# A change to a kernel

A Trainium2 kernel in Tile. Each change is traced through the code before it is run; then its result is given, and at the end why.

## The inputs

From the reference program:

~~~python
D_MODEL = 1024
BATCH = 1
SEQ = 512
DEPTH = 2
N_MIXERS = 4
EPS = 1e-6
D_FF = 2816
REL_BUCKETS = 32
REL_MAX_DIST = 2048
REL_HEADS = 8
A_HEADS = 8
A_HEAD_DIM = D_MODEL // A_HEADS
IDX_HEADS = 8
IDX_DIM = 64
TOPK_MAX = 256
Q_BLOCK = 128
A_SPLITS = (D_MODEL, 2 * D_MODEL, 3 * D_MODEL,
            3 * D_MODEL + IDX_HEADS * IDX_DIM,
            3 * D_MODEL + IDX_HEADS * IDX_DIM + IDX_DIM)
A_IN = 3 * D_MODEL + IDX_HEADS * IDX_DIM + IDX_DIM + IDX_HEADS
B_CHUNK = 128
B_HALF = 3 * D_MODEL
B_GROUPS = 8
C_KERNEL = 31
D_PAIRS = ((128, 1), (512, 4), (2048, 16))
D_NGROUPS = len(D_PAIRS)
D_HEADS = 8
D_HEAD_DIM = 64
D_BLOCK = 128
D_SPAN = D_BLOCK * max(dil for _, dil in D_PAIRS)
D_IN = 3 * D_NGROUPS * D_HEADS * D_HEAD_DIM
D_OUT = D_HEADS * D_HEAD_DIM
kernel_name = "hybrid_interleaved_dsa_gmlp_conv_dilated"
_drawn_inputs = setup_inputs
def setup_inputs(seed: int = 0) -> dict:
    key = jax.random.key(seed)
    ks = jax.random.split(key, 32)
    nrm = lambda k, shape, s: jax.random.normal(k, shape, jnp.float32) * s
    nA, nB, nC, nD = n_uses(0), n_uses(1), n_uses(2), n_uses(3)
    D = D_MODEL
    return {
        "x": nrm(ks[0], (BATCH, SEQ, D), 1.0),
        "norm_g": 1.0 + nrm(ks[1], (DEPTH, 3, D), 0.05),
        "final_g": 1.0 + nrm(ks[2], (D,), 0.05),
        "ffn_w_in": nrm(ks[3], (DEPTH, 2, D, 2 * D_FF), D ** -0.5),
        "ffn_w_out": nrm(ks[4], (DEPTH, 2, D_FF, D), D_FF ** -0.5),
        "rel_table": nrm(ks[5], (REL_BUCKETS, REL_HEADS), 0.5),
        "a_w_in": nrm(ks[6], (nA, D, A_IN), D ** -0.5),
        "a_w_out": nrm(ks[7], (nA, D, D), D ** -0.5),
        "b_w_in": nrm(ks[8], (nB, D, 2 * B_HALF), D ** -0.5),
        "b_b_in": nrm(ks[9], (nB, 2 * B_HALF), 0.02),
        "b_ln_g": 1.0 + nrm(ks[10], (nB, B_HALF), 0.05),
        "b_ln_b": nrm(ks[11], (nB, B_HALF), 0.02),
        "b_w_sp": nrm(ks[12], (nB, B_GROUPS, B_CHUNK, B_CHUNK), B_CHUNK ** -0.5),
        "b_b_sp": 1.0 + nrm(ks[13], (nB, B_GROUPS, B_CHUNK), 0.05),
        "b_w_out": nrm(ks[14], (nB, B_HALF, D), B_HALF ** -0.5),
        "c_w_pw1": nrm(ks[15], (nC, D, 2 * D), D ** -0.5),
        "c_b_pw1": nrm(ks[16], (nC, 2 * D), 0.02),
        "c_w_dw": nrm(ks[17], (nC, C_KERNEL, D), C_KERNEL ** -0.5),
        "c_b_dw": nrm(ks[18], (nC, D), 0.02),
        "c_ln_g": 1.0 + nrm(ks[19], (nC, D), 0.05),
        "c_ln_b": nrm(ks[20], (nC, D), 0.02),
        "c_w_pw2": nrm(ks[21], (nC, D, D), D ** -0.5),
        "c_b_pw2": nrm(ks[22], (nC, D), 0.02),
        "d_w_in": nrm(ks[23], (nD, D, D_IN), D ** -0.5),
        "d_w_out": nrm(ks[24], (nD, D_OUT, D), D_OUT ** -0.5),
    }
def setup_inputs(seed=0):
    import zlib
    import numpy as np
    out = dict(_drawn_inputs(seed))
    spreads = {}
    factors = {'b_b_in': 3.843, 'b_ln_g': 3.371, 'b_ln_b': 8.0, 'b_b_sp': 3.186}
    for name, (base, spread) in spreads.items():
        noise = np.random.default_rng([zlib.crc32(name.encode()), seed]).standard_normal(out[name].shape)
        drawn = base * np.exp(spread * noise) if base else spread * noise
        out[name] = __import__('jax').numpy.asarray(drawn.astype(out[name].dtype))
    for name, factor in factors.items():
        out[name] = (out[name] * factor).astype(out[name].dtype)
    return out
~~~

## The kernel

This version passes the check below. Parts that the changes do not touch are left out, as marked.

~~~python
import itertools
import math
from contextlib import ExitStack
import numpy as np
import concourse.bass as bass
import concourse.tile as tile
from concourse import mybir
from concourse.masks import make_identity
from concourse._compat import with_exitstack
F32 = mybir.dt.float32
F32R = mybir.dt.float32r
I32 = mybir.dt.int32
AF = mybir.ActivationFunctionType
ALU = mybir.AluOpType
PSUM = bass.MemoryType.PSUM
P = 128
D = 1024
S = 512
KD = D // P
NT = S // P
DFF = 2816
EPS = 1e-6
HEADS = 8
IDX_HEADS = 8
IDX_DIM = 64
TOPK = 128
BUCKETS = 32
MAX_DIST = 2048
BH = 3072
NBH = BH // P
GROUPS = 8
GT = NBH // GROUPS
MAGIC = float(0x5F3759DF)
NOT_CAUSAL = -3.0e38
TAKEN = -3.3e38
MASKED = -3.0e38
LOAD = 8
HALF = S // 2
PLAIN = 4
CHUNKS = (2, 4, 3)
FFN_PLAN = "P" * 8 + "SS" + "P" * 8 + "SSSS" + "P" * 8 + "SSS" + "P" * 6
PLAN = FFN_PLAN + "P" * 37 + FFN_PLAN + FFN_PLAN + "P" * 72 + FFN_PLAN
LAST = 2 * CHUNKS[-1]
WARM = 24
N_LOADS = sum(4 if k == "S" else 1 for k in PLAN)
N_PIECES = N_LOADS * LOAD
TBW = 640
class WeightStream:
    RINGS = {"raw": 4, "r22": 2, "w": 3, "x": 2}
    FORMS = 7
# ... lines 51 to 64 left out
        self.raw, self.conv = {}, {}
# ... lines 66 to 68 left out
        self.current, self.at_unit, self.at = -1, -1, LOAD
# ... lines 70 to 74 left out
    def _free(self, ring, below):
        used, n = self.used[ring], self.RINGS[ring]
        return len(used) < n or used[-n] < below
    def _load_to(self, n, between=None):
        while self.loaded < min(n, N_LOADS):
# ... lines 80 to 83 left out
            if ring == "r22":
                t = self.spool.tile([P, LOAD * P], F32, tag="r22", bufs=2, name=f"raw{i}")
            else:
                t = self.pool.tile([P, LOAD * P], F32, tag="raw", bufs=4, name=f"raw{i}")
            self.used[ring].append(last)
            if between is None:
                self.nc.sync.dma_start(t, self.dram[i])
            else:
                half = LOAD // 2 * P
                self.nc.sync.dma_start(t[:, :half], self.dram[i, :, :half])
                between()
                self.nc.sync.dma_start(t[:, half:], self.dram[i, :, half:])
            self.raw[i] = t
            self.loaded += 1
    def _parts(self, u, ring):
        if ring is None:
            self.conv[u] = self.extra
            return self.extra
        pool = self.pool if ring == "w" else self.spool
        hi = pool.tile([P, LOAD * P], F32R, tag=ring + "hi", bufs=self.RINGS[ring], name=f"whi{u}")
        lo = pool.tile([P, LOAD * P], F32R, tag=ring + "lo", bufs=self.RINGS[ring], name=f"wlo{u}")
        self.used[ring].append(u)
        self.conv[u] = (hi, lo)
        return hi, lo
    def _split(self, src, hi, lo, s=slice(0, LOAD * P)):
        self.nc.scalar.activation(hi[:, s], src[:, s], AF.Copy)
        self.lo_engine.tensor_tensor(lo[:, s], src[:, s], hi[:, s].bitcast(F32), op=ALU.subtract)
    def start(self, between):
        self._load_to(1, between)
    def first_half(self):
        hi, lo = self._parts(0, "w")
        self._split(self.raw[0], hi, lo, slice(0, LOAD // 2 * P))
        self.converted = 1
    def _prepare(self, u):
# ... lines 118 to 131 left out
        if f in (1, 2):
            t = self.spool.tile([P, LOAD * P], F32, tag="wsum", bufs=2, name=f"wsum{u}")
# ... lines 134 to 169 left out
    def _next(self):
        if self.current < self.at_unit + 1:
            self.current = self.at_unit + 1
        u = self.at_unit = self.current
        if u and self.units[u][0] == "P":
            self._convert_to(u + 1 + min(4, u + 1))
        if self.converted <= u:
            self._convert_to(u + 1)
        assert self.converted > u
        return u
    def ahead(self):
        self.current = self.at_unit + 1
        self._convert_to(self.current + 5)
# ... lines 183 to 195 left out
    def form(self, f, specs):
        assert self.at == LOAD
        u = self._next()
        assert self.units[u][0] == "F" and self.units[u][2] == f
        if f == 0:
            self.specs += specs
        return self.conv[u]
    def background_until(self, done):
        while not done():
            self.background.pop(0)()
@with_exitstack
def tile_trunk(ctx: ExitStack, tc, specs_out, xT, wst, gT, gl, rel, onehot, bu, bv, lng, lnb, wspT, bsp, out):
    nc = tc.nc
    const = ctx.enter_context(tc.tile_pool(name="const", bufs=1))
    wpool = ctx.enter_context(tc.tile_pool(name="wpool", bufs=1))
    small = ctx.enter_context(tc.tile_pool(name="small", bufs=1))
    psum = ctx.enter_context(tc.tile_pool(name="psum", bufs=1, space=PSUM))
    dram = ctx.enter_context(tc.tile_pool(name="dram", bufs=1, space=bass.MemoryType.DRAM))
    ctx.enter_context(tc.manual_schedule())
    counter = [0]
    def uname(s):
        counter[0] += 1
        return f"{s}_{counter[0]}"
    def pad(pool, size):
        pool.tile([P, size // 4], F32, name=uname("pad"))
    W = WeightStream(nc, wpool, wst)
    mm = nc.tensor.matmul
    def bank(tag="acc"):
        return psum.tile([P, 512], F32, tag=tag, bufs=4, name=uname(tag))
    H = [const.tile([P, S], F32, name=f"h{j}") for j in range(KD)]
    pad(const, 480)
    XH = [const.tile([P, S], F32R, name=f"xh{j}") for j in range(KD)]
    XL = [const.tile([P, S], F32R, name=f"xl{j}") for j in range(KD)]
    pad(const, 32)
    pad(small, 64)
    g_sb = const.tile([P, 7, KD], F32, name="g_sb")
    nc.scalar.dma_start(g_sb, gT)
    W.start(lambda: nc.sync.dma_start(H[0], xT[0]))
    for j in range(1, KD):
        if j in (2, 4, 6):
            W._load_to(j // 2 + 1)
        nc.sync.dma_start(H[j], xT[j])
    ident = const.tile([P, P], F32, name="ident")
    make_identity(nc, ident)
    ones = const.tile([P, P], F32, name="ones")
    nc.vector.memset(ones, 1.0)
    ones_r = const.tile([P, P], F32R, name="ones_r")
# ... lines 243 to 246 left out
    def rsqrt(v, shape):
        i = small.tile(shape, I32, tag=f"s0_{shape[1]}", bufs=1, name=uname("nwi"))
        t = small.tile(shape, F32, tag=f"s1_{shape[1]}", bufs=1, name=uname("nwt"))
        y = small.tile(shape, F32, tag=f"nwy{shape[1]}", bufs=1, name=uname("nwy"))
        nc.vector.tensor_scalar(i, v.bitcast(I32), 1, None, op0=ALU.logical_shift_right)
        nc.vector.tensor_scalar(y.bitcast(I32), i, -1.0, MAGIC, op0=ALU.mult, op1=ALU.add)
        for _ in range(3):
            nc.vector.tensor_tensor(t, y, y, op=ALU.mult)
            nc.vector.scalar_tensor_tensor(t, t, -0.5, v, op0=ALU.mult, op1=ALU.mult)
            nc.vector.scalar_tensor_tensor(y, t, 1.5, y, op0=ALU.add, op1=ALU.mult)
        return y
    acc = [None]
    def weigh(j, norm):
        g = g_sb[:, norm, j:j + 1]
        nc.scalar.activation(XH[j], H[j], AF.Copy, scale=g)
        nc.vector.scalar_tensor_tensor(XL[j], H[j], g, XH[j].bitcast(F32), op0=ALU.mult, op1=ALU.subtract)
    def square(j, s=slice(0, S), adder=nc.vector):
        if j == 0:
            if s.start == 0:
                acc[0] = small.tile([P, S], F32, tag="acc", bufs=1, name=uname("sqacc"))
            nc.scalar.activation(acc[0][:, s], H[j][:, s], AF.Square)
        else:
            sq = small.tile([P, S], F32, tag="s0_512", bufs=1, name=uname("sq"))
            nc.scalar.activation(sq[:, s], H[j][:, s], AF.Square)
            adder.tensor_tensor(acc[0][:, s], acc[0][:, s], sq[:, s], op=ALU.add)
    behind_it = []
    def prepare(j, norm):
        g = g_sb[:, norm, j:j + 1]
        nc.scalar.activation(XH[j], H[j], AF.Copy, scale=g)
        if j == 0:
            acc[0] = small.tile([P, S], F32, tag="acc", bufs=1, name=uname("sqacc"))
            nc.scalar.activation(acc[0], H[j], AF.Square)
        else:
            sq = small.tile([P, S], F32, tag=f"s{j % 2}_512", bufs=1, name=uname("sq"))
            nc.scalar.activation(sq, H[j], AF.Square)
        def rest():
            nc.vector.scalar_tensor_tensor(XL[j], H[j], g, XH[j].bitcast(F32), op0=ALU.mult, op1=ALU.subtract)
            if j:
                nc.vector.tensor_tensor(acc[0], acc[0], sq, op=ALU.add)
        behind_it.append(rest)
        while len(behind_it) > (j < KD - 1):
            behind_it.pop(0)()
    def mul3(ps, w, x, first, last, **kw):
        (wh, wl), (xh, xl) = w, x
        mm(ps, wh, xh, start=first, stop=False, **kw)
        mm(ps, wh, xl, start=False, stop=False, **kw)
        mm(ps, wl, xh, start=False, stop=last, **kw)
    def x_parts(k):
        return XH[k], XL[k]
    def group(banks, cols, K, spec, parts=x_parts, hooks={}, stop=True):
        for k in range(K):
            for ps, c in zip(banks, cols):
                mul3(ps, W.take(spec(k, c)), parts(k), k == 0, stop and k == K - 1)
            if k in hooks:
                hooks[k]()
        if K in hooks:
            hooks[K]()
    def single(ps, c, K, spec, parts=x_parts):
        for k in range(K):
            mul3(ps, W.take(spec(k, c)), parts(k), k == 0, k == K - 1)
    def split(src, hi, lo):
        nc.scalar.activation(hi, src, AF.Copy)
        nc.vector.tensor_tensor(lo, src, hi.bitcast(F32), op=ALU.subtract)
    def parts_of_squares():
        ah = small.tile([P, S], F32R, tag="s0_512", bufs=1, name=uname("ah"))
        al = small.tile([P, S], F32R, tag="s1_512", bufs=1, name=uname("al"))
        split(acc[0], ah, al)
        return ah, al
    def scale_columns(ps, parts):
        for t in range(NT):
            for part in parts:
                mm(ps[:, 2 * t:2 * t + 2], part[:, t * P:(t + 1) * P], ones_r[:, :2], start=part is parts[0],
                   stop=part is parts[1])
        v = small.tile([P, NT], F32, tag="vcol", bufs=1, name=uname("vcol"))
        nc.vector.tensor_scalar(v, ps[:, :2 * NT].rearrange("p (t e) -> p t e", e=2)[:, :, 0], 1.0 / D, EPS,
                                op0=ALU.mult, op1=ALU.add)
        return rsqrt(v, [P, NT])
    def scale_rows(rc, ps, halves=True):
        for t in range(NT):
            mm(ps[:, t * P:(t + 1) * P], rc[:, t:t + 1].broadcast_to([P, P]), ident, start=True, stop=True)
        rb = small.tile([P, S], F32, tag="nwy512", bufs=1, name=uname("rb"))
        rh = small.tile([P, S], F32, tag="ms", bufs=1, name=uname("rh")) if halves else None
        nc.scalar.activation(rb, ps, AF.Copy)
        if halves:
            nc.scalar.activation(rh, ps, AF.Copy, scale=0.5)
        return rb, rh
    def norm_hooks(R, ps, k):
        def parts():
            R["sq"] = parts_of_squares()
        def columns():
            R["c"] = scale_columns(ps, R["sq"])
        def rows():
            R["b"], _ = scale_rows(R["c"], ps, False)
        return {k: parts, k + 1: columns, k + 2: rows}
    def ffn(layer, which, norm, finish, begin=None, hooks=None, aside=None, last=None, tags=("acc", "aux")):
        NJ = DFF // P
        KP = KD // 2
        tag_of = lambda i: tags[i % 2]
        n1, n2 = slice(0, HALF), slice(HALF, S)
        with tc.tile_pool(name=uname("ffn"), bufs=1) as fp:
            W.spool = fp
            pad(fp, 352 if begin else 448)
            TH = [fp.tile([P, 4, HALF], F32R, name=uname("th")) for _ in range(KP)]
            TL = [fp.tile([P, 4, HALF], F32R, name=uname("tl")) for _ in range(KP)]
            def gate_tile():
                return fp.tile([P, 2, S], F32, tag="gate", bufs=2, name=uname("gate"))
            def y_tiles():
                return (fp.tile([P, 2, S], F32R, tag="yh", bufs=4, name=uname("yh")),
                        fp.tile([P, 2, S], F32R, tag="yl", bufs=4, name=uname("yl")))
            spare = y_tiles()
            pad(fp, 256)
            if begin:
                begin(spare)
            def temp(name, width=S):
                return fp.tile([P, width], F32, tag=name, bufs=1, name=uname(name))
            def sums(kp):
                xg, t = [temp("m1"), temp("m5")], [temp("u2"), temp("u3")]
                for i in range(2):
                    k = 2 * kp + i
                    nc.scalar.activation(xg[i], H[k], AF.Copy, scale=g_sb[:, norm, k:k + 1])
                tt = nc.vector.tensor_tensor
                tt(t[0][:, n1], xg[0][:, n2], xg[0][:, n1], op=ALU.subtract)
                tt(t[0][:, n2], xg[1][:, n2], xg[0][:, n2], op=ALU.subtract)
                tt(t[1][:, n1], xg[1][:, n2], t[0][:, n1], op=ALU.subtract)
                tt(t[1][:, n2], xg[1][:, n1], t[1][:, n1], op=ALU.subtract)
                for i in range(2):
                    split(t[i], *(x[kp][:, 2 * i:2 * i + 2].rearrange("p a b -> p (a b)") for x in (TH, TL)))
            def right(f, kp):
                if f in (0, 3, 5):
                    k, s = ((2 * kp, n1), (2 * kp + 1, n1), (2 * kp + 1, n2))[(0, 3, 5).index(f)]
                    return XH[k][:, s], XL[k][:, s]
                i = {1: 0, 4: 1, 2: 2, 6: 3}[f]
                return TH[kp][:, i], TL[kp][:, i]
            def spec_in(k, c):
                return ("ffn_w_in", (layer, which), k * P, [(0, c * P, P)])
            def spec_pairs(pair):
                return [spec_in(2 * kp + odd, col + pair + p)
                        for odd, col in ((0, 0), (0, NJ), (1, NJ), (1, 0)) for p in range(2) for kp in range(KP)]
            R, Y, later = {}, [], []
            def as_y(g):
                yh, yl = y_tiles()
                flat = "p a b -> p (a b)"
                nc.scalar.activation(yh.rearrange(flat), g.rearrange(flat), AF.Copy)
                later.append(lambda: nc.vector.tensor_tensor(yl.rearrange(flat), g.rearrange(flat),
                                                             yh.rearrange(flat).bitcast(F32), op=ALU.subtract))
                Y.append((yh, yl))
            def step():
                for _ in range(min(1, len(later))):
                    later.pop(0)()
            def flush():
                while later:
                    later.pop(0)()
            def plain_pairs(banks, g):
                for i in range(2):
                    nc.vector.tensor_tensor(g[:, i], banks[2 * i], R["b"], op=ALU.mult)
                nc.scalar.activation(g, g, AF.Silu)
                def up():
                    for i in range(2):
                        nc.vector.tensor_tensor(g[:, i], g[:, i], banks[2 * i + 1], op=ALU.mult)
                later.append(up)
                later.append(lambda: as_y(g))
            def two_pairs(pair, tag, between=()):
                A, B, C = bank(tag), bank(tag), bank(tag)
                g = gate_tile()
                specs = spec_pairs(pair)
                copies = {}
                def product(f, ps, first, last, name=None):
                    wh, wl = W.form(f, specs)
                    for p in range(2):
                        for kp in range(KP):
                            s = slice((p * KP + kp) * P, (p * KP + kp + 1) * P)
                            mul3(ps[:, p * HALF:(p + 1) * HALF], (wh[:, s], wl[:, s]), right(f, kp),
                                 first and kp == 0 and p == 0, last and kp == KP - 1, skip_group_check=True)
                    if name:
                        copy(name, ps)
                    W.ahead()
                def copy(name, ps):
                    copies[name] = temp(name)
                    nc.scalar.activation(copies[name], ps, AF.Copy)
                def halves(x):
                    return x.rearrange("p (q n) -> p q n", n=HALF)
                between = list(between)
                def tick():
                    if between:
                        between.pop(0)()
                    step()
                product(0, A, True, True, "m1")
                tick()
                product(1, C, True, True, "m5")
                tick()
                product(2, A, False, True, "u2")
                tick()
                product(3, B, True, True)
                nc.vector.tensor_tensor(g[:, :, n1], halves(B), halves(copies["m1"]), op=ALU.add)
                tick()
                product(4, A, False, True, "u3")
                nc.vector.tensor_tensor(copies["u3"], copies["u3"], copies["m5"], op=ALU.add)
                tick()
                product(5, C, False, True)
                nc.vector.tensor_tensor(g[:, :, n2], halves(C), halves(copies["u2"]), op=ALU.add)
                nc.vector.tensor_tensor(g, g, R["b"].unsqueeze(1).broadcast_to([P, 2, S]), op=ALU.mult)
                tick()
                product(6, A, False, True)
                flush()
                def up():
                    nc.vector.tensor_tensor(g[:, :, n1], g[:, :, n1], halves(A), op=ALU.mult)
                    nc.vector.tensor_tensor(g[:, :, n2], g[:, :, n2], halves(copies["u3"]), op=ALU.mult)
                later.append(lambda: nc.scalar.activation(g, g, AF.Silu))
                later.append(up)
                later.append(lambda: as_y(g))
            def scale():
                R["ps"] = R.get("ps") or bank(tags[1])
                R["c"] = scale_columns(R["ps"], R["sq"])
            def spread():
                R["b"], R["h"] = scale_rows(R["c"], R["ps"])
            def hook(k):
                if hooks:
                    hooks[k]()
                elif k == 5:
                    scale()
                elif k == 7:
                    spread()
                elif k == 3:
                    R["sq"] = parts_of_squares()
                if k > 3 + (not hooks):
                    sums(k - 4 - (not hooks))
            banks = [bank(tags[0]) for _ in range(4)]
            group(banks, [0, NJ, 1, NJ + 1], KD, spec_in, hooks={k: lambda k=k: hook(k) for k in range(KD)})
            g = [gate_tile() for _ in range(2)]
            R["ps"] = R.get("ps") or bank(tags[1])
            rest = [bank(tags[1]) for _ in range(2)]
            if not hooks:
                plain_pairs(banks, g[0])
            single(rest[0], 2, KD, spec_in)
            if hooks:
                R["sq"] = parts_of_squares()
                scale()
            else:
                sums(3)
            step()
            single(rest[1], NJ + 2, KD, spec_in)
            if hooks:
                spread()
                plain_pairs(banks, g[0])
            step()
            rest.append(bank(tags[1]))
            single(rest[2], 3, KD, spec_in)
            step()
            rest.append(bank(tags[1]))
            single(rest[3], NJ + 3, KD, spec_in)
            flush()
            done, n_dp = 0, 0
            for ci, dps in enumerate(CHUNKS):
                p0 = done
                if ci:
                    Y.clear()
                done += 2 * dps
                if ci == 0:
                    done += PLAIN
                for i in range(dps):
                    pair = PLAIN + 2 * n_dp
                    between = ()
                    if n_dp == 0:
                        between = [lambda: plain_pairs(rest, g[1])]
                    if aside:
                        aside(n_dp)
                    if last and n_dp == sum(CHUNKS) - 1:
                        between = last[0](bank("acc"), gate_tile)
                    two_pairs(pair, tag_of(n_dp), between)
                    n_dp += 1
                flush()
                n_k = done - p0
                tag0 = tag_of(n_dp)
                tag1 = tag_of(n_dp + 1)
                def spec_out(k, c, p0=p0):
                    return ("ffn_w_out", (layer, which), (p0 + k) * P, [(0, c * P, P)])
                def y_parts(k, s=slice(0, S)):
                    return Y[k // 2][0][:, k % 2, s], Y[k // 2][1][:, k % 2, s]
                end = ci == len(CHUNKS) - 1
                if end and last:
                    W.extra = [x[0].rearrange("p a b -> p (a b)") for x in (TH, TL)]
                    last[1](n_k, spec_out, y_parts, R["c"], temp)
                    continue
                if end:
                    W.spool = None
                def add(j, ps):
                    t = gate_tile()[:, 0]
                    nc.vector.tensor_tensor(t, ps, R["h"], op=ALU.mult)
                    nc.vector.tensor_tensor(H[j], H[j], t, op=ALU.add)
                    if end:
                        finish(j)
                first = [bank(tag0) for _ in range(4)]
                group(first, range(4), n_k, spec_out, y_parts)
                for j in range(4):
                    add(j, first[j])
                for j in range(4, KD):
                    ps = bank(tag1)
                    single(ps, j, n_k, spec_out, y_parts)
                    add(j, ps)
    def load_table(oh_sb):
        rel_sb = bp.tile([BUCKETS, HEADS], F32, name="rel_sb")
        nc.gpsimd.dma_start(rel_sb, rel)
        nc.gpsimd.dma_start(oh_sb, onehot)
        return rel_sb, oh_sb
    def bias_rows(rel_sb, oh_sb, oh):
        rows = bp.tile([HEADS, TBW], F32, name="rows")
        rh = bp.tile([BUCKETS, HEADS], F32R, name="rh")
        rl = bp.tile([BUCKETS, HEADS], F32R, name="rl")
        nc.scalar.activation(oh, oh_sb, AF.Copy)
        split(rel_sb, rh, rl)
        for s in (slice(0, TBW // 2), slice(TBW // 2, TBW)):
            ps = bank("aux")
            mm(ps[:HEADS, :TBW // 2], rh, oh[:, s], start=True, stop=False)
            mm(ps[:HEADS, :TBW // 2], rl, oh[:, s], start=False, stop=True)
            nc.vector.tensor_copy(rows[:, s], ps[:HEADS, :TBW // 2])
        d = dram.tile([HEADS, TBW], F32, name="dist_rows")
        nc.gpsimd.dma_start(d, rows)
        return d, dram.tile([HEADS, P, TBW], F32, name="dist")
    def spread_bias(rows, d, h):
        nc.scalar.dma_start(d[h], bass.AP(tensor=rows.tensor, offset=rows.offset + h * TBW, ap=[[0, P], [1, TBW]]))
    def mixer_a(dist, next_norm):
        QI0 = 3 * D
        KI0 = QI0 + IDX_HEADS * IDX_DIM
        WI0 = KI0 + IDX_DIM
        def spec_a(k, c):
            if c == "kw":
                return ("a_w_in", (0,), k * P, [(0, KI0, IDX_DIM), (IDX_DIM, WI0, IDX_HEADS)])
            return ("a_w_in", (0,), k * P, [(0, c, P)])
        with ExitStack() as stack:
            ap = stack.enter_context(tc.tile_pool(name="mixa", bufs=1))
            V = [ap.tile([P, D], F32, name=f"v{t}") for t in range(NT)]
            score = {b: ap.tile([P, (b + 1) * P], F32, name=f"score{b}") for b in range(1, NT)}
            pad(ap, 288)
            rq = ap.tile([P, NT], F32, name="rq")
            caus = ap.tile([P, P], F32, name="caus")
            nc.gpsimd.memset(caus, 0.0)
            nc.gpsimd.affine_select(out=caus, in_=caus, compare_op=ALU.is_ge, fill=MASKED, base=0,
                                    pattern=[[-1, P]], channel_multiplier=1)
            mask = {0: caus}
            R = {}
            kw, ps = bank(), bank()
            pq = [bank("aux") for _ in range(4)]
            group([kw] + pq, ["kw"] + [QI0 + P * i for i in range(4)], KD, spec_a, hooks=norm_hooks(R, ps, 4))
            rb = R["b"]
            QK = {}
            def projections(heads, tag):
                for h in heads:
                    for which in range(2):
                        ps = bank(tag)
                        for k in range(KD):
                            mul3(ps, W.take(spec_a(k, which * D + h * P)), x_parts(k), k == 0, k == KD - 1)
                            yield
                        t = ap.tile([P, S], F32, tag="qk", bufs=12, name=uname("qk"))
# ... lines 600 to 604 left out
            def max8(b, m):
                m[0] = ap.tile([P, 8], F32, tag="m8", bufs=4, name=uname("m8"))
                nc.vector.max(m[0], score[b])
            def replace8(b, m):
                nc.vector.match_replace(out=score[b], in_to_replace=m[0], in_values=score[b], imm_value=TAKEN)
            def to_mask(b):
                nc.vector.tensor_scalar(score[b], score[b], (TAKEN + NOT_CAUSAL) / 2, MASKED,
                                        op0=ALU.is_gt, op1=ALU.mult)
                mask[b] = score[b]
            def top_k(b):
                m = [None]
                return [lambda: max8(b, m), lambda: replace8(b, m)] * (TOPK // 8) + [lambda: to_mask(b)]
            def interleave(a, b):
                pairs = [f for ab in zip(a, b) for f in ab]
                n = min(len(a), len(b))
                return pairs + a[n:] + b[n:]
            with tc.tile_pool(name="mixai", bufs=1) as ip:
                ki = ip.tile([P, S], F32, name="ki")
                kh = ip.tile([P, S], F32R, name="kh")
                kl = ip.tile([P, S], F32R, name="kl")
                wiT = ip.tile([IDX_DIM + IDX_HEADS, S], F32, name="wiT")
                wi = ip.tile([P, NT, IDX_HEADS], F32, name="wi")
# ... lines 627 to 634 left out
                for h in range(IDX_HEADS):
                    a, b = (lo, hi) if h % 2 == 0 else (hi, lo)
                    t = ip.tile([P, S], F32R, name=f"qs{h}")
# ... lines 638 to 655 left out
                def score_one(b, h):
# ... lines 657 to 662 left out
                    rl = ip.tile([P, S], F32, tag="rl", bufs=3, name=uname("rl"))
# ... lines 664 to 674 left out
                def v_half(c, tag):
                    banks = [bank(tag) for _ in range(NT)]
                    for k in range(KD):
                        wh, wl = W.take(*[spec_a(k, 2 * D + c * 512 + i * P) for i in range(4)])
                        for t in range(NT):
                            xh, xl = XH[k][:, t * P:(t + 1) * P], XL[k][:, t * P:(t + 1) * P]
                            mm(banks[t], xh, wh, start=k == 0, stop=False)
                            mm(banks[t], xl, wh, start=False, stop=False)
                            mm(banks[t], xh, wl, start=False, stop=k == KD - 1)
                        for _ in range(min(3, len(todo))):
                            score_one(*todo.pop(0))
                    for t in range(NT):
                        nc.scalar.activation(V[t][:, c * 512:(c + 1) * 512], banks[t], AF.Copy,
                                             scale=R["c"][:, t:t + 1])
                W.pops = 2
# ... lines 690 to 693 left out
            vp = stack.enter_context(tc.tile_pool(name="mixav", bufs=1))
            pad(vp, 352)
            O = {}
            first = []
            def spec_o(k, c):
                return ("a_w_out", (0,), k * P, [(0, c * P, P)])
            def out_first():
                first.extend(bank() for _ in range(4))
                for k in range(HEADS - 1):
                    while k not in O:
                        yield
                    for j in range(3):
                        mul3(first[j], W.take(spec_o(k, j)), O[k], k == 0, False)
                        yield
            fill = itertools.chain(projections(range(4, HEADS), "acc"), out_first())
            def filler(n):
                for _ in range(n):
                    next(fill, None)
            prob, tb, turned = {}, {}, {}
            def load_bias(h):
                t = vp.tile([P, S], F32, tag="tb", bufs=3, name=uname("tb"))
                nc.gpsimd.dma_start(t, bass.AP(tensor=dist.tensor, offset=dist.offset + h * P * TBW + P - 1,
                                               ap=[[TBW - 1, P], [1, S]]))
                tb[h] = t
            def logits(h, b):
# ... lines 719 to 721 left out
                lg = vp.tile([P, S], F32, tag="lg", bufs=2, name=uname("lg"))
                pr = vp.tile([P, S], F32, tag="pr", bufs=5, name=uname("pr"))
                st = vp.tile([P, 4], F32, tag="st", bufs=5, name=uname("st"))
                nc.vector.scalar_tensor_tensor(lg[:, :n], ps[:, :n], rq[:, b:b + 1], tb[h][:, S - n:], op0=ALU.mult,
                                               op1=ALU.add)
                W.background_until(lambda: b in mask)
                nc.vector.tensor_tensor_reduce(out=lg[:, :n], in0=lg[:, :n], in1=mask[b], scale=1.0,
                                               scalar=-3.4e38, op0=ALU.add, op1=ALU.max, accum_out=st[:, 0:1])
# ... lines 730 to 732 left out
            def normalize(h, b):
                n = (b + 1) * P
                pr, st = prob[h, b]
                nc.vector.reciprocal(st[:, 3:4], st[:, 2:3])
                nc.vector.tensor_scalar(pr[:, :n], pr[:, :n], st[:, 3:4], None, op0=ALU.mult)
            def turn(h, b):
                n = (b + 1) * P
                pr, _ = prob.pop((h, b))
                ps = bank("aux")
                for j in range(b + 1):
                    nc.tensor.transpose(ps[:, j * P:(j + 1) * P], pr[:, j * P:(j + 1) * P], ident)
                pT = vp.tile([P, S], F32, tag="pT", bufs=2, name=uname("pT"))
                nc.scalar.activation(pT[:, :n], ps[:, :n], AF.Copy)
                turned[h, b] = pT
            po = [None]
            def values(h, b):
                if b == 0:
                    po[0] = first[3] if first else bank()
                pT = turned.pop((h, b))
                for j in range(b + 1):
                    mm(po[0][:, b * P:(b + 1) * P], V[j][:, h * P:(h + 1) * P], pT[:, j * P:(j + 1) * P],
                       start=j == 0, stop=j == b)
                if b == NT - 1:
                    oh = vp.tile([P, S], F32R, name=f"oh{h}")
                    ol = vp.tile([P, S], F32R, name=f"ol{h}")
                    split(po[0], oh, ol)
                    O[h] = (oh, ol)
# ... lines 760 to 781 left out
            def finish(j, ps):
                nc.vector.tensor_tensor(H[j], ps, H[j], op=ALU.add)
                prepare(j, next_norm)
# ... lines 785 to 788 left out
            last = HEADS - 1
            group(first[3:], [3], last, spec_o, lambda k: O[k], stop=False)
            for j in range(4):
                mul3(first[j], W.take(spec_o(last, j)), O[last], False, True)
                finish(j, first[j])
            for j in range(4, KD):
                ps = bank("aux")
                single(ps, j, HEADS, spec_o, lambda k: O[k])
                finish(j, ps)
    def mixer_b(next_norm):
        with tc.tile_pool(name="mixb", bufs=1) as bp:
            V = [bp.tile([P, BH], F32, name=f"bv{t}") for t in range(NT)]
            wT = bp.tile([P, GROUPS, P], F32, name="wT")
            wsum = bp.tile([P, GROUPS, P], F32, name="wsum")
            bs = bp.tile([P, GROUPS, P], F32, name="bs")
            bu_sb = bp.tile([P, NBH], F32, name="bu_sb")
            lng_sb = bp.tile([P, NBH], F32, name="lng_sb")
            lnb_sb = bp.tile([P, NBH], F32, name="lnb_sb")
            stats = bp.tile([P, NT, 6, 6], F32, name="stats")
            mv = bp.tile([P, NT, 2], F32, name="mv")
            ve = bp.tile([P, NT], F32, name="ve")
            pad(bp, 32)
            R = {}
            with tc.tile_pool(name="mixbv", bufs=1) as vp:
                bias = vp.tile([P, BH], F32, name="bias")
# ... lines 814 to 820 left out
                nc.gpsimd.affine_select(out=wT, in_=wT, compare_op=ALU.is_ge, fill=0.0, base=0,
                                        pattern=[[0, GROUPS], [1, P]], channel_multiplier=-1)
                hooks = norm_hooks(R, bank("aux"), 4)
                for c in range(6):
                    tag = "aux" if c % 2 else "acc"
                    banks = [bank(tag) for _ in range(NT)]
                    for k in range(KD):
                        wh, wl = W.take(*[("b_w_in", (0,), k * P, [(0, BH + c * 512 + i * P, P)]) for i in range(4)])
                        for t in range(NT):
                            xh, xl = XH[k][:, t * P:(t + 1) * P], XL[k][:, t * P:(t + 1) * P]
                            mm(banks[t], xh, wh, start=k == 0, stop=False)
                            mm(banks[t], xl, wh, start=False, stop=False)
                            mm(banks[t], xh, wl, start=False, stop=k == KD - 1)
                        if c == 0 and k in hooks:
                            hooks[k]()
                        if c == 1 and k == 3:
                            for g2 in range(2):
# ... lines 838 to 842 left out
                    for t in range(NT):
                        z = vp.tile([P, 512], F32, tag="z", bufs=2, name=uname("z"))
                        sl = slice(c * 512, (c + 1) * 512)
                        nc.vector.scalar_tensor_tensor(z, banks[t], R["c"][:, t:t + 1], bias[:, sl],
                                                       op0=ALU.mult, op1=ALU.add)
                        nc.scalar.activation(V[t][:, sl], z, AF.Gelu_apprx_tanh)
# ... lines 849 to 855 left out
            def normalize(c, t):
                v = V[t][:, c * 512:(c + 1) * 512]
                nc.vector.tensor_scalar(v, v, mv[:, t, 0:1], rs[:, t:t + 1], op0=ALU.subtract, op1=ALU.mult)
                normed[0] += 1
            W.background += [lambda c=c, t=t: normalize(c, t) for c in range(6) for t in range(NT)]
            CH = 8
            with tc.tile_pool(name="mixbu", bufs=1) as up:
                Y = {}
                def u_part(d):
                    ps = bank("acc")
                    single(ps, d, KD, lambda k, c: ("b_w_in", (0,), k * P, [(0, c * P, P)]))
                    u = up.tile([P, S], F32, tag="u", bufs=3, name=uname("u"))
                    nc.vector.tensor_tensor(u, ps, rb, op=ALU.mult)
                    nc.scalar.activation(u, u, AF.Gelu_apprx_tanh, bias=bu_sb[:, d:d + 1])
                    return u
                def gated(d, u):
                    g = d // GT
                    W.background_until(lambda: normed[0] >= NT * (d // 4 + 1))
                    ps = bank("aux")
                    for t in range(NT):
                        mm(ps[:, t * P:(t + 1) * P], V[t][:, d * P:(d + 1) * P], wT[:, g, :], start=True, stop=True)
                    t1 = up.tile([P, P], F32, tag="t1", bufs=2, name=uname("t1"))
                    nc.vector.scalar_tensor_tensor(t1, wsum[:, g, :], lnb_sb[:, d:d + 1], bs[:, g, :],
                                                   op0=ALU.mult, op1=ALU.add)
                    y = up.tile([P, NT, P], F32, tag="y", bufs=1, name=uname("y"))
# ... lines 881 to 885 left out
                    yh = up.tile([P, S], F32R, tag="byh", bufs=CH + 1, name=uname("byh"))
                    yl = up.tile([P, S], F32R, tag="byl", bufs=CH + 1, name=uname("byl"))
                    split(yf, yh, yl)
                    Y[d] = (yh, yl)
                def out_part(ch):
                    d0 = ch * CH
                    last = d0 + CH == NBH
                    def spec(k, c):
                        return ("b_w_out", (0,), (d0 + k) * P, [(0, c * P, P)])
                    banks = {j: bank("acc") for j in range(4)} if last else {}
                    if last:
                        group(banks.values(), range(4), CH, spec, lambda k: Y[d0 + k])
                    for j in range(KD):
                        if j not in banks:
                            banks[j] = bank("aux" if last else "acc")
                            single(banks[j], j, CH, spec, lambda k: Y[d0 + k])
                        nc.vector.tensor_tensor(H[j], banks[j], H[j], op=ALU.add)
                        if last:
                            prepare(j, next_norm)
# ... lines 905 to 913 left out
    def into(norm):
        return lambda j: prepare(j, norm)
    def behind(k):
        if k + 1 < KD:
            weigh(k + 1, 0)
        square(k)
        if k == 3:
            dist.extend(bias_rows(*table))
    W.first_half()
    weigh(0, 0)
    with tc.tile_pool(name="bias", bufs=1) as bp:
        table, dist = [], []
        def begin(spare):
            oh, oh_sb = (t.rearrange("p a b -> p (a b)")[:BUCKETS, :TBW] for t in spare)
            table.extend(load_table(oh_sb.bitcast(F32)))
            table.append(oh)
        ffn(0, 0, 0, into(1), begin, {k: lambda k=k: behind(k) for k in range(KD)},
            aside=lambda i: 0 < i <= HEADS and spread_bias(*dist, i - 1))
    mixer_a(dist[1], 2)
    ffn(0, 1, 2, into(3))
    ffn(1, 0, 3, into(4), tags=("aux", "acc"))
    mixer_b(5)
    turned, final = [None], {}
    def turn_back(t, half):
        ps = turned[0]
        for i in range(4):
            nc.tensor.transpose(ps[:, i * P:(i + 1) * P], H[4 * half + i][:, t * P:(t + 1) * P], ident)
        if not half:
            final[t] = W.spool.tile([P, D], F32, tag=("r22", "wsum")[t // 2], bufs=2, name=uname("turned"))
        nc.scalar.activation(final[t][:, half * 512:(half + 1) * 512], ps, AF.Copy)
    gains = []
    def last_block(ps, tile):
        turned[0] = ps
        def load_gains():
            t = tile()
            nc.gpsimd.dma_start(t, bass.AP(tensor=gl.tensor, offset=gl.offset, ap=[[0, P], [1, D]]))
            gains.extend(t[:, half] for half in range(2))
            turn_back(1, 0)
        turn = [lambda a=a: turn_back(*a) for a in ((0, 0), (0, 1), (1, 1))]
        return turn[:2] + [lambda: None] * 2 + [load_gains, turn[2]]
    def last_product(n_k, spec, y_parts, rc, temp):
        rh = temp("last_rh", NT)
        nc.vector.tensor_scalar(rh, rc, 0.5, None, op0=ALU.mult)
        sums = temp("last_sums", 2 * NT)
        weights = {}
        def product(t, half, ps, k):
            if k not in weights:
                weights[k] = W.take(*[spec(k, c) for c in range(KD)])
            s = slice(half * 512, (half + 1) * 512)
            wh, wl = (w[:, s] for w in weights[k])
            yh, yl = y_parts(k, slice(t * P, (t + 1) * P))
            mm(ps, yh, wh, start=k == 0, stop=False)
            mm(ps, yl, wh, start=False, stop=False)
            mm(ps, yh, wl, start=False, stop=k == n_k - 1)
        weighed = {}
        def rest(t, half, ps):
            x = final[t][:, half * 512:(half + 1) * 512]
            nc.vector.scalar_tensor_tensor(x, ps, rh[:, t:t + 1], x, op0=ALU.mult, op1=ALU.add)
            junk = small.tile([P, S], F32, tag="s0_512", bufs=1, name=uname("junk"))
            i = 2 * t + half
            nc.scalar.activation(junk, x, AF.Square, accum_out=sums[:, i:i + 1])
            y = weighed[t, half] = temp(("m1", "m5", "u2", "u3")[i % 4])
            nc.vector.tensor_tensor(y, x, gains[half], op=ALU.mult)
        def store(t):
            v = small.tile([P, 1], F32, tag="v", bufs=1, name=uname("v"))
            nc.vector.tensor_tensor(v, sums[:, 2 * t:2 * t + 1], sums[:, 2 * t + 1:2 * t + 2], op=ALU.add)
            nc.vector.tensor_scalar(v, v, 1.0 / D, EPS, op0=ALU.mult, op1=ALU.add)
            rs = rsqrt(v, [P, 1])
            for half, queue in ((0, nc.scalar), (1, nc.sync)):
                y = weighed[t, half]
                if half:
                    nc.vector.tensor_scalar(y, y, rs[:, :1], None, op0=ALU.mult)
                else:
                    nc.scalar.activation(y, y, AF.Copy, scale=rs[:, :1])
                queue.dma_start(out[t, :, half * 512:(half + 1) * 512], y)
        group2 = [(t, half, bank("aux")) for t in range(2) for half in range(2)]
        for k in range(n_k):
            for t, half, ps in group2:
                product(t, half, ps, k)
            if k < 4:
                turn_back(2 + k // 2, k % 2)
        for t, half, ps in group2:
            rest(t, half, ps)
            if half:
                store(t)
        for t in range(2, NT):
            for half in range(2):
                ps = bank("acc")
                for k in range(n_k):
                    product(t, half, ps, k)
                rest(t, half, ps)
            store(t)
    ffn(1, 1, 5, None, last=(last_block, last_product))
    assert len(W.specs) == N_PIECES
    specs_out += W.specs
def _buckets():
    m = np.arange(TBW)
    d = np.maximum(S - 1 - m, 0)
    half = BUCKETS // 2
    df = np.maximum(d, 1).astype(np.float32)
    large = half + (np.log(df / np.float32(half)) / np.float32(math.log(MAX_DIST / half))
                    * np.float32(BUCKETS - half)).astype(np.int32)
    b = np.where(d < half, d, np.minimum(large, BUCKETS - 1))
    return (np.arange(BUCKETS)[:, None] == b[None, :]).astype(np.float32)
def kernel(**inputs):
    import concourse.bacc as bacc
    from concourse.bass_utils import run_bass_kernel_spmd
    a = {k: np.asarray(v) for k, v in inputs.items()}
    c = np.ascontiguousarray
    gains = np.concatenate([a["norm_g"].reshape(6, D), a["final_g"].reshape(1, D)], axis=0)
    arrays = {
        "xT": c(a["x"][0].T.reshape(KD, P, S)),
        "wst": np.zeros((N_LOADS, P, LOAD * P), np.float32),
        "gT": c(gains.reshape(7, KD, P).transpose(2, 0, 1)),
        "gl": c(a["final_g"].reshape(D)),
        "rel": c(a["rel_table"]),
        "onehot": _buckets(),
        "bu": c(a["b_b_in"][0, :BH].reshape(NBH, P).T),
        "bv": c(a["b_b_in"][0, BH:]),
        "lng": c(a["b_ln_g"][0].reshape(NBH, P).T),
        "lnb": c(a["b_ln_b"][0].reshape(NBH, P).T),
        "wspT": c(a["b_w_sp"][0].transpose(2, 0, 1)),
        "bsp": c(a["b_b_sp"][0].reshape(GROUPS * P)),
    }
    nc = bacc.Bacc("TRN2", target_bir_lowering=False, num_devices=1, dynamic_dma_scratch_size=8192)
    aps = [nc.dram_tensor(f"in_{n}", v.shape, mybir.dt.from_np(v.dtype), kind="ExternalInput").ap()
           for n, v in arrays.items()]
    out = nc.dram_tensor("out_0", (NT, P, D), F32, kind="ExternalOutput").ap()
    specs = []
    with tile.TileContext(nc) as tc:
        tile_trunk(tc, specs, *aps, out)
    wst = arrays["wst"].reshape(N_LOADS, P, LOAD, P)
    for i, (name, lead, r0, cols) in enumerate(specs):
        w = a[name][lead]
        for to, frm, n in cols:
            wst[i // LOAD, :, i % LOAD, to:to + n] = w[r0:r0 + P, frm:frm + n]
    r = run_bass_kernel_spmd(nc, [{f"in_{n}": v for n, v in arrays.items()}], core_ids=[0])
    got = r.results[0]["out_0"]
    return c(got.reshape(1, S, D))
~~~

## The check

Each version is built for the chip and then run in the instruction-level simulator with its race detector on. The run must end, and the outputs must be finite and agree with the reference within bounds. A version can fail by a data race, a semaphore race, a deadlock, NaN or inf, wrong values, a read of memory that it has not written, or a refusal by the build. The simulator fills memory that was never written with NaN and refuses most reads of bytes that still belong to an earlier tile. Tile gives a tile its slot at its first write; tiles of one tag take their slots in the order in which the code first writes them, while other ready work may be reordered; a deadlock over slots is found when the kernel is built.

## Change 1, to the kernel above

~~~diff
--- before.py
+++ after.py
@@ -396,9 +396,10 @@
             def flush():
                 while later:
                     later.pop(0)()
-            def plain_pairs(banks, g):
+            def plain_gates(banks, g):
                 for i in range(2):
                     nc.vector.tensor_tensor(g[:, i], banks[2 * i], R["b"], op=ALU.mult)
+            def plain_pairs(banks, g):
                 nc.scalar.activation(g, g, AF.Silu)
                 def up():
                     for i in range(2):
@@ -476,25 +477,31 @@
             R["ps"] = R.get("ps") or bank(tags[1])
             rest = [bank(tags[1]) for _ in range(2)]
             if not hooks:
-                plain_pairs(banks, g[0])
+                plain_gates(banks, g[0])
             single(rest[0], 2, KD, spec_in)
             if hooks:
                 R["sq"] = parts_of_squares()
                 scale()
             else:
+                plain_pairs(banks, g[0])
                 sums(3)
-            step()
             single(rest[1], NJ + 2, KD, spec_in)
             if hooks:
                 spread()
-                plain_pairs(banks, g[0])
+                plain_gates(banks, g[0])
             step()
             rest.append(bank(tags[1]))
             single(rest[2], 3, KD, spec_in)
             step()
+            if hooks:
+                plain_pairs(banks, g[0])
+            plain_gates(rest, g[1])
             rest.append(bank(tags[1]))
             single(rest[3], NJ + 3, KD, spec_in)
-            flush()
+            step()
+            if hooks:
+                step()
+            plain_pairs(rest, g[1])
             done, n_dp = 0, 0
             for ci, dps in enumerate(CHUNKS):
                 p0 = done
@@ -506,8 +513,6 @@
                 for i in range(dps):
                     pair = PLAIN + 2 * n_dp
                     between = ()
-                    if n_dp == 0:
-                        between = [lambda: plain_pairs(rest, g[1])]
                     if aside:
                         aside(n_dp)
                     if last and n_dp == sum(CHUNKS) - 1:
@@ -1002,7 +1007,9 @@
                 for k in range(n_k):
                     product(t, half, ps, k)
                 rest(t, half, ps)
-            store(t)
+                if (t, half) == (NT - 1, 0):
+                    store(t - 1)
+        store(NT - 1)
     ffn(1, 1, 5, None, last=(last_block, last_product))
     assert len(W.specs) == N_PIECES
     specs_out += W.specs
~~~

### Trace

1. The diff, hunk by hunk.
   - Hunk 1 splits `plain_pairs`. `plain_gates` does the two VectorE multiplies `g[:, i] = banks[2*i] * R["b"]`. `plain_pairs` keeps Silu and the two appends to `later` (`up`, then `as_y`).
   - Hunk 2 re-places these calls around the four `single(rest[i], ...)` runs. It drops one `step()`, makes the final `flush()` one step (two with hooks), and moves the gates of `g[1]` before `rest[3]`. Tags touched: `gate` (2 slots), `yh`/`yl` (4), and the PSUM tags `acc`/`aux` (4 each).
   - Hunk 3 drops the `between` entry that called `plain_pairs(rest, g[1])` after product 0 of the first `two_pairs`.
   - Hunk 4 moves `store(2)` behind `rest(3, 0)` and puts `store(NT - 1)` after the loop. Tags touched: `m1`, `m5`, `u2`, `u3`, `v`, `s0_1`, `s1_1`, `nwy1` and `last_sums`.

2. Is `R["b"]` written before its first read? Without hooks, `hook(7)` calls `spread()` inside the `group` call, ahead of `plain_gates(banks, g[0])`. With hooks, `spread()` stands on the line before that call. `plain_gates(rest, g[1])` comes later on both paths. The name is bound and the bytes written each time.

3. Does `plain_gates(rest, g[1])` index a bank that is not yet in the list? It reads `banks[0]` and `banks[2]`. `rest` starts with two entries, and `rest.append(bank(tags[1]))` with `single(rest[2], 3, KD, spec_in)` precedes the call, so entries 0 and 2 exist and hold finished products (columns 2 and 3). `up` reads entries 1 and 3 and is built by `plain_pairs(rest, g[1])` after `single(rest[3], ...)`. Both indices are good.

4. The `later` queue without hooks, by hand.
   - After `single(rest[0])`, `plain_pairs(banks, g[0])` gives [up0, as_y0].
   - After `rest[1]`, the step runs up0. After `rest[2]`, the step runs as_y0, which writes `yh` and appends yl0. After `rest[3]`, the step runs yl0, leaving the queue empty.
   - `plain_pairs(rest, g[1])` leaves [up1, as_y1].
   - In the first `two_pairs`, the tick after product 0 runs up1, after product 1 as_y1, and after product 2 yl1.

   Formerly the tick popped `plain_pairs` and then stepped, so up1 ran at the same place. Silu on `g[0]` precedes up0, and gates precede Silu, so the arithmetic order is kept.

5. The queue with hooks, by hand.
   - The two steps after `rest[1]` and `rest[2]` find an empty queue; `min(1, len(later))` makes them no-ops.
   - `plain_pairs(banks, g[0])` gives [up0, as_y0]. After `rest[3]` the two steps run both, leaving [yl0].
   - `plain_pairs(rest, g[1])` makes it [yl0, up1, as_y1].
   - Ticks of the first pair run yl0 after product 0, up1 after 1, as_y1 after 2 and yl1 after product 3's gate write.

   `Y.append` therefore sees g0 and then g1, and the later pairs follow, so `y_parts(k)` maps k = 0..7 as before.

6. Can the third gate tile overwrite `g[0]` too soon, or wait for a reader that comes later? There are two slots: g0, g1, then the pair's `g` in g0's slot. Its first write is in the line after `product(3, B, True, True)`. The last reader of g0 is yl0, which runs before the first pair without hooks and after product 0 with hooks. Both are earlier in code, so no cycle forms. The second pair takes g1's slot; its last reader yl1 runs at the latest in the tick after product 3 of the first pair, and `flush()` after product 6 bounds it anyway.

7. PSUM slots for the late `rest[3]`. Without hooks the `tags[1]` order is `R["ps"]`, rest0, rest1, rest2, rest3. The fifth takes the slot of `R["ps"]`, whose last readers are the two ScalarE copies in `scale_rows`, earlier in code. With hooks the two `bias_rows` banks come first in this `ffn`, and the seventh first write there, rest3, again takes the slot of `R["ps"]` after `spread()`. The new VectorE reads touch rest0 and rest2 while TensorE fills rest3. The Trainium skill's PSUM page places collisions per bank and quadrant, and these are different banks.

8. First pair's A, B, C take the slots of banks[0..2] in `tags[0]`. Entries 0 and 2 are read by `plain_gates`, 1 and 3 by up0, and up0 has run before the pair on both paths. The second pair takes `tags[1]` slots 0..2 of `rest`, read at the latest by up1 in the first pair. No reader lies behind a reuse.

9. Operands of the new call: one PSUM tensor (`banks[2*i]`) and one SBUF tensor (`R["b"]`) into an fp32 SBUF gate. The PSUM page allows a VectorE instruction one tensor input from PSUM. The instruction itself is unchanged.

10. Could `sums(3)` suffer from Silu now standing in front of it? It uses `m1`, `m5`, `u2`, `u3`, and writes `TH`/`TL` for kp = 3. The first reader is product 1 of the first pair, after all of this. Silu works on a gate tile. `sums(3)` shares no buffer with it.

11. `yh`/`yl` with four slots: `spare` is at most the first, Y0..Y3 follow, and the fourth Y reuses the slot of `spare`, whose `bias_rows` reads lie in `hook(3)`. The count and order of `y_tiles()` calls are unchanged.

12. The tail: is a `weighed` tile replaced before `store(2)` reads it? Indices i = 4, 5 put t = 2 in `m1` and `m5`; `rest(3, 0)` has i = 6 and takes `u2`, last used by t = 1 and consumed by `store(1)`. `rest(3, 1)` takes `u3`. So `m1` and `m5` stay whole until `store(2)`. `sums` columns 4 and 5 are written in `rest(2, *)`; `rest(3, 0)` writes column 6 only.

13. Does each store run once? `(t, half) == (NT - 1, 0)` holds once, with t - 1 = 2; `store(NT - 1)` sits at function level, after `rest(3, 1)` wrote column 7. `v` and the `rsqrt` tiles have one slot each, and `store(2)` uses up its `rs` in its own lines before `store(3)` writes them. `junk` keeps its order.

14. Removed `between`: `between = ()` remains for the first pair, `list(between)` is empty and `tick` still steps. The last pair, n_dp = 8, still gets `last[0]`. The `take` and `form` order is untouched, so the weight order stays; the left-out `_convert_to` and `take` lines get the same call sequence.

15. Weighing up: no fault was found. The riskiest access is the first pair's `g` write into g0's slot with yl0 deferred on the hooked path; the tick after product 0 runs yl0 before product 3's write and closes it. The forecast is that the version passes.

Verdict before the run: it passes the check (chance of passing: 93 in 100).

### Result

The version passed the check. It also gave the right result on a Trainium2 chip.

## Why change 1 passed

A near version deadlocked:

~~~text
DeadlockException: Deadlock detected!
Tile raw17_849 (needed by I-850, InstDMACopy from kernel.py::90) is waiting for a slot of tag 'raw' of pool 'wpool' (bufs=4); all of that tag's slots are held by raw12_495, raw13_643, raw15_647, raw16_653.
Tile gate_66_611 (needed by I-755, InstTensorTensor from kernel.py::441) is waiting for a slot of tag 'gate' of pool 'ffn_5' (bufs=2); all of that tag's slots are held by gate_48_428, gate_49_429.
If the tiles on a line above must be live at the same time, raise bufs= for their tag or give some of them another tag.
  line 1048, in kernel: with tile.TileContext(nc) as tc:
~~~

From that version to this one:

~~~diff
--- before.py
+++ after.py
@@ -500,4 +500,6 @@
             single(rest[3], NJ + 3, KD, spec_in)
             step()
+            if hooks:
+                step()
             plain_pairs(rest, g[1])
             done, n_dp = 0, 0
~~~

The weak spot is the hooked path. Two `gate` slots hold `g[0]` and `g[1]`, and the first `two_pairs` writes a third gate tile directly after `product(3, B, True, True)`. The last reader of `g[0]` is the `yl` subtract, which `as_y` appends to the end of `later`, so it must be issued before that write.

With `if hooks: step()`, the two steps after `rest[3]` run up0 and as_y0, so `later` is [yl0] when `plain_pairs(rest, g[1])` adds up1 and as_y1. The tick after product 0 then runs yl0, three products before the write.

The near version lacks that step. After up0, `later` is [as_y0, up1, as_y1]. The tick after product 0 runs as_y0, which puts yl0 behind up1 and as_y1. The ticks after products 1 and 2 run those two. The third gate write comes next, and yl0 only in the tick after it. The write waits for a slot whose last reader is issued later on the same engine.

The message fits: `gate_66_611`, needed by I-755, an InstTensorTensor, finds both slots held by `gate_48_428` and `gate_49_429`. I-755 is likely the add into `g[:, :, n1]`, in the hooked first `ffn`. The `raw17_849` line is likely a consequence, as weight loads stall behind it. The rule, bufs=2 with a slot released after its last reader, comes from code and message.

The trace in hindsight. The forecast was right. Step 5 decided it, running the hooked queue to [yl0, up1, as_y1], and step 6 drew the consequence for the third gate tile. Step 15 named that access as the riskiest, with the line that closes it; the near version's deadlock is on that tag. The recounts hold: `i % 4` in step 12, the seventh `aux` first write of that `ffn` in step 7, the spare plus four Y tiles in step 11. Step 14 leans on the left-out `_convert_to` and `take`; the pass settles that doubt for this build, as it does the moved stores in the tail. The run on the chip also gave the right result.

To carry over. When a flush of deferred work becomes counted steps, run the queue by hand on each path, including items that append further items, and check that the last reader of at least one slot in a two-slot tag is issued before the third tile's first write.
